# A change to a kernel

A Trainium2 kernel in raw Bass. Each change is traced through the code before it is run; then its result is given, and at the end why.

## The inputs

From the reference program:

~~~python
D_MODEL = 1024
BATCH = 1
SEQ = 1024
DEPTH = 2
DEC_BATCH = 8
DEC_SEQ = 16
PAST_LEN = 512
CHUNK = 64
EPS = 1e-6
N_AB = (DEPTH + 1) // 2
N_C = DEPTH // 2
DN_HEADS = 8
DN_DK = 64
DN_DV = 64
CONV_W = 4
DN_QKV = DN_HEADS * (2 * DN_DK + DN_DV)
GLA_HEADS = 8
GLA_DK = 32
GLA_DV = 64
GLA_RANK = 16
GLA_NORMALIZER = 16.0
AB_SIZES = (DN_HEADS * DN_DK, DN_HEADS * DN_DK, DN_HEADS * DN_DV,
            DN_HEADS, DN_HEADS, DN_HEADS * DN_DV,
            GLA_HEADS * GLA_DK, GLA_HEADS * GLA_DK, GLA_HEADS * GLA_DV,
            GLA_RANK, GLA_HEADS * GLA_DV)
AB_IN = sum(AB_SIZES)
AB_MIX = DN_HEADS * DN_DV + GLA_HEADS * GLA_DV
C_HEADS = 16
C_HD = 64
C_BAND_CHUNKS = 8
C_PAST = C_BAND_CHUNKS * CHUNK
C_BAND = C_PAST + CHUNK
MAX_REL = 128
D_FF = ((8 * D_MODEL // 3 + 255) // 256) * 256
kernel_name = 'hybrid_streaming_gdn_gla_chunkattn_step'
~~~

The reference program's inputs, by name, type and shape:

~~~text
x_prompt: float32 [1, 1024, 1024]
x_sample: float32 [8, 16, 1024]
state_dn_conv: float32 [1, 8, 3, 1536]
state_dn: float32 [1, 8, 8, 64, 64]
state_gla: float32 [1, 8, 8, 32, 64]
cache_c_k: float32 [1, 8, 512, 16, 64]
cache_c_v: float32 [1, 8, 512, 16, 64]
ab_norm: float32 [1, 1024]
ab_w_in: float32 [1, 1024, 3616]
dn_conv_w: float32 [1, 4, 1536]
dn_a_log: float32 [1, 8]
dn_dt_bias: float32 [1, 8]
dn_out_norm: float32 [1, 64]
gla_gk_w2: float32 [1, 16, 256]
gla_gk_b: float32 [1, 256]
gla_out_norm: float32 [1, 64]
ab_w_out: float32 [1, 1024, 1024]
c_norm: float32 [1, 1024]
c_w_qkv: float32 [1, 1024, 3072]
c_rel_bias: float32 [1, 16, 257]
c_w_out: float32 [1, 1024, 1024]
ffn_norm: float32 [2, 1024]
ffn_w_gu: float32 [2, 1024, 5632]
ffn_w_down: float32 [2, 2816, 1024]
final_norm: float32 [1024]
~~~

## The kernel

This version passes the check below. Parts that the changes do not touch are left out, as marked.

~~~python
from contextlib import ExitStack, contextmanager
import numpy as np
import concourse.bass as bass
from concourse import mybir
F32 = mybir.dt.float32
F32R = mybir.dt.float32r
U8 = mybir.dt.uint8
ALU = mybir.AluOpType
ACT = mybir.ActivationFunctionType
AX_X = mybir.AxisListType.X
ds = bass.ds
P = 128
D = 1024
KT = D // P
LP, BS, LS = 1024, 8, 16
T = LP + BS * LS
NT = T // P
NPT = LP // P
G, GN = 3, T // 3
H, DK = 8, 64
GK = 32
# ... lines 22 to 31 left out
FF = 2816
# ... lines 33 to 35 left out
LEVELS = [1, 2, 4, 8, 16, 32, 64]
RL = 384
NMISC = 48
SBUF_END = 229344
def shape_constants():
    a = np.arange(P)
    row, col = a[:, None], a[None, :]
# ... lines 43 to 58 left out
    up = [(row // (2 * s) == col // (2 * s)) & (row % (2 * s) < s) & (col % (2 * s) >= s) for s in LEVELS]
# ... lines 60 to 75 left out
class Env:
    def __init__(self, nc, dram):
        self.nc, self.d = nc, dram
        self.top = ExitStack()
        self.scr = {}
        self.times = {}
# ... lines 82 to 84 left out
    def stage(self):
        before = self.nc.snapshot_sems()
        with ExitStack() as ctx:
            yield ctx
        self.nc.clear_and_free_semaphores(self.nc.allocated_since(before))
        self.nc.all_engine_barrier()
    def at(self, name, shape, offset, dt=F32):
        return self.nc.alloc_sbuf_tensor_at(self.own(name), shape, dt, offset=offset)
    def place(self):
        return -(-self.nc.sbuf_base // 32) * 32
# ... lines 95 to 97 left out
    def sb(self, ctx, name, shape, dt=F32):
        return ctx.enter_context(self.nc.sbuf_tensor(self.own(name), shape, dt))
    def sem(self, ctx, *names):
        out = [self.nc.alloc_semaphore(name=self.own(x)) for x in names]
        return out if len(out) > 1 else out[0]
    def split(self, ctx, name):
        return tuple(self.sb(ctx, f"{name}_{part}", [P, KT, T], F32R) for part in ("high", "low"))
    def keep_warm(self, count, bank=7):
        for _ in range(count):
            self.nc.tensor.matmul(self.PS[:, bank, :], self.ident, self.cf[:, 0:512], start=True, stop=True)
    def dram(self, name, shape, kind="Internal"):
        self.scr[name] = self.nc.dram_tensor(f"{name}_dram", shape, F32, kind=kind).ap()
        return self.scr[name]
class Part:
    def __init__(self, sync, gpsimd, tensor, scalar, vector, credits):
        self.sync, self.gpsimd, self.tensor, self.scalar, self.vector = sync, gpsimd, tensor, scalar, vector
        self.credits = credits
def together(e, ctx, *parts):
    block = ctx.enter_context(e.nc.Block())
    @block.sync
    def _(sp):
# ... lines 119 to 124 left out
    def _(pool):
# ... lines 126 to 130 left out
    def _(pe):
# ... lines 132 to 136 left out
    def _(act):
# ... lines 138 to 142 left out
    def _(dve):
# ... lines 144 to 147 left out
def load_norm(e, hT, wraw, ws):
    nc, d, PS, xT, ident = e.nc, e.d, e.PS, e.xT, e.ident
    kept_cols = e.cf.shape[1]
    hi, lo = hT
# ... lines 152 to 156 left out
    at = list(e.gain_of).index("ab") * KT
# ... lines 158 to 160 left out
    row, rt = e.mix_row, e.mix_by_token
    with e.stage() as ctx:
# ... lines 163 to 187 left out
        def _(sp):
# ... lines 189 to 213 left out
        def _(pe):
            def spread_group(j):
                pe.wait_ge(inverted, j + 1)
                if j == 1:
                    pe.wait_ge(gains_kept, 1)
                if j == 2:
                    pe.wait_ge(row_kept, 1)
                for n in range(TPG):
                    t = j * TPG + n
                    m = nc.tensor.matmul(row_bank(j)[:, n * P:(n + 1) * P], bc(rt[:, t:t + 1], (P, P)), ident,
                                         start=True, stop=True)
                m.then_inc(spread, 1)
# ... lines 226 to 243 left out
        def _(act):
# ... lines 245 to 270 left out
        def _(dve):
            def low_part(t):
                dve.wait_ge(high, t + 1)
                nc.vector.tensor_tensor(lo[:, :, tile(t)], gained[:, t % 2], hi[:, :, tile(t)], ALU.subtract).then_inc(low, 1)
# ... lines 275 to 278 left out
            for t in range(NT):
                dve.wait_ge(turned, 2 * t + 2)
                nc.vector.tensor_copy(xT[:, 4:8, tile(t)], half(t, 1)).then_inc(kept_second, 1)
                if t >= 2:
                    dve.wait_ge(low, t - 1)
# ... lines 284 to 297 left out
        def _(pool):
# ... lines 299 to 301 left out
            for s in range(2):
# ... lines 303 to 305 left out
                nc.gpsimd.tensor_tensor(ws[:, s, 1], wraw[:, s], ws[:, s, 0], ALU.subtract).then_inc(w_low, 1)
def product_split(nc, PS, banks, w, src, kts, between=None):
    last = len(kts) - 1
    for n, k in enumerate(kts):
        if between and n in between:
            between[n]()
        (wh, wl) = w(k)
        for p, j in [(p, j) for p in range(3) for j in range(G)]:
            sh, sl = src(k, j)
            m = nc.tensor.matmul(PS[:, banks + j, 0:GN], wl if p == 2 else wh, sl if p == 1 else sh,
                                 start=(n == 0 and p == 0), stop=(n == last and p == 2))
    return m
def split_tile(e, pool, i, s, raw, ws, w_in, mm, high, split, ahead=0):
# ... lines 319 to 322 left out
    e.nc.gpsimd.tensor_copy(ws[:, s, 0], raw[:, s]).then_inc(high, 1)
    pool.wait_ge(high, n + 1)
    e.apart(pool)
    e.nc.gpsimd.tensor_tensor(ws[:, s, 1], raw[:, s], ws[:, s, 0], ALU.subtract).then_inc(split, 1)
def parts(hT):
# ... lines 328 to 333 stand in the diff
        self.e, self.nc, self.PS, self.xT = e, e.nc, e.PS, e.xT
        self.gain, self.hT = e.gains[:, at:at + KT], hT
        self.row, self.by_token = e.norm_row, e.norm_by_token
        self.eps = e.sb(ctx, "norm_eps", [P, 1])
        (self.eps_set, self.summed, self.rooted, self.inverted, self.spread, self.kept, self.high, self.low) = e.sem(
            ctx, "norm_eps_set", "norm_summed", "norm_rooted", "norm_inverted", "norm_spread", "norm_row_kept", "hT_high",
            "hT_low")
    def bank(self, j):
        return self.PS[:, 7 - j % 2, 0:GN]
    def sums(self, pe):
        for t in range(NT):
            m = self.nc.tensor.matmul(self.PS[:, 6, t:t + 1], self.row[:, t * P:(t + 1) * P], self.e.ones[:, 0:1],
                                      start=True, stop=True)
        m.then_inc(self.summed, 1)
    def spread_group(self, pe, j):
        pe.wait_ge(self.inverted, 1)
        if j >= 2:
            pe.wait_ge(self.kept, j - 1)
        for n in range(GN // P):
            t = j * (GN // P) + n
            m = self.nc.tensor.matmul(self.bank(j)[:, n * P:(n + 1) * P], bc(self.by_token[:, t:t + 1], (P, P)),
# ... lines 355 to 361 stand in the diff
    def root(self, act):
        act.wait_ge(self.eps_set, 1)
        act.wait_ge(self.summed, 1)
        self.nc.scalar.activation(self.by_token[:], self.PS[:, 6, 0:NT], ACT.Sqrt, scale=1.0 / D, bias=self.eps[:, 0:1]
                                  ).then_inc(self.rooted, 1)
    def keep_group(self, act, j):
        act.wait_ge(self.spread, j + 1)
        self.nc.scalar.copy(self.row[:, j * GN:(j + 1) * GN], self.bank(j)).then_inc(self.kept, 1)
    def set_eps(self, dve):
# ... lines 371 to 377 stand in the diff
        dve.wait_ge(self.high, j * KT + k + 1)
        self.nc.vector.scalar_tensor_tensor(out=self.hT[1][:, k, c], in0=self.xT[:, k, c], scalar=self.gain[:, k:k + 1],
                                            in1=self.hT[0][:, k, c], op0=ALU.mult, op1=ALU.subtract).then_inc(self.low, 1)
    def invert(self, dve):
        dve.wait_ge(self.rooted, 1)
        self.nc.vector.reciprocal(self.by_token[:], self.by_token[:]).then_inc(self.inverted, 1)
def ffn(e, ctx, w_gu, w_down, hT, norm, raw, w, room, wd, act_t, seam=None, follow=None):
    nc, d, PS, xT, ident = e.nc, e.d, e.PS, e.xT, e.ident
# ... lines 386 to 392 stand in the diff
    rawd = room[:, 0:2 * D].rearrange("p (s c) -> p s c", s=2)
    sg = room[:, 2 * D:2 * D + T]
    gu_split, hi_done = (seam.gu_split, seam.hi_done) if seam else e.sem(ctx, "gu_split", "w_hi_done")
    (g_in, u_in, d_in, d_split, gu_mm, down_mm, gate_scaled, silu_done, silu_scaled, multiplied, act_hi, act_lo,
     x_added, x_squared, sq_added) = e.sem(
        ctx, "w_gate_in", "w_up_in", "w_down_in", "down_split", "gu_mm", "down_mm", "gate_scaled",
        "silu_done", "silu_scaled", "multiplied", "act_hi", "act_lo", "x_added", "x_squared", "x_sq_added")
# ... lines 400 to 406 left out
    else:
        next_in = [e.sem(ctx, f"next_w_in{n}") for n in range(2)]
        squares = [room[:, 0:T], sg]
    A, B = 0, 3
    PIECES, BANKS = G * KT, 5
    DOWN0, ADDED0 = FC * KT, 8 + (FC - 1) * KT
    def group(j):
        return slice(j * GN, (j + 1) * GN)
    def y_bank(t, h):
        return PS[:, 6 + h if t < 2 * TPG + 1 else 2 * (t - 2 * TPG - 1) + h, :]
    def sync(sp):
        def gate_up(i, f):
            for s in range(2):
                if not isinstance(i, int) or f:
                    sp.wait_ge(gu_split, i * 4 + f * 2 + s - 1)
                sp.dma_start(raw[:, s], wv[:, :, ds(i * 256 + s * FF + f * P, P)]).then_inc(gu_in[s], 16)
# ... lines 423 to 430 stand in the diff
            gate_up(i + 1, 0)
        gate_up(FC - 1, 1)
        down(FC - 1)
# ... lines 434 to 442 left out
        else:
            sp.wait_ge(gu_split, 4 * FC)
            for n in range(2):
                sp.dma_start(raw[:, n], follow.view[:, :, n * P:(n + 1) * P]).then_inc(next_in[n], 16)
    def gpsimd(pool):
        p = nc.gpsimd
        def gate_up(i, f):
            for s in range(2):
                pool.wait_ge(gu_in[s], (i * 2 + f + 1 - ahead) * 16)
                pool.wait_ge(gu_mm, i * 4 + f * 2 + s + 1)
                e.apart(pool)
                p.tensor_copy(w[:, s, 0], raw[:, s]).then_inc(hi_done, 1)
                pool.wait_ge(hi_done, i * 5 + 2 * f + s + 1)
                e.apart(pool)
                p.tensor_tensor(w[:, s, 1], raw[:, s], w[:, s, 0], ALU.subtract).then_inc(gu_split, 1)
        def down(i):
# ... lines 459 to 461 left out
            p.tensor_copy(wd[:, 0], rawd).then_inc(hi_done, 1)
            pool.wait_ge(hi_done, i * 5 + 5)
            e.apart(pool)
            p.tensor_tensor(wd[:, 1], rawd, wd[:, 0], ALU.subtract).then_inc(d_split, 1)
        def split_next(n):
            pool.wait_ge(next_in[n], 16)
            pool.wait_ge(gu_mm, 4 * FC + n + 1)
            p.tensor_copy(w[:, n, 0], raw[:, n]).then_inc(follow.w_high, 1)
            pool.wait_ge(follow.w_high, n + 1)
            p.tensor_tensor(w[:, n, 1], raw[:, n], w[:, n, 0], ALU.subtract).then_inc(follow.w_low, 1)
        def add_square(n):
            pool.wait_ge(x_squared, n + 1)
            if n > 1:
                pool.wait_ge(sq_added, n - 1)
            p.tensor_tensor(row[:], row[:], squares[n % 2], ALU.add).then_inc(sq_added, 1)
        def add_square_piece(j, n):
            pool.wait_ge(x_squared, j * KT + n + 1)
# ... lines 479 to 486 stand in the diff
            gate_up(i + 1, 0)
        gate_up(FC - 1, 1)
        down(FC - 1)
# ... lines 490 to 493 left out
        else:
            split_next(0)
            split_next(1)
            follow.load(pool)
# ... lines 498 to 504 stand in the diff
                    pe.wait_ge((gate_scaled, multiplied)[s], i * 2 + 1)
                elif isinstance(i, int) and i == 0:
# ... lines 507 to 520 stand in the diff
                seam.wait_group(pe, j)
                for k in range(KT):
                    pe.wait_ge(norm.low, j * KT + k + 1)
                    if j == G - 1 and k == KT // 2:
                        seam.wait_squares(pe)
                        norm.sums(pe)
                    for p in range(3):
                        m = nc.tensor.matmul(PS[:, A + j, 0:GN], w[:, 0, int(p == 2), k], parts(hT)(k, j)[int(p == 1)],
                                             start=(k == 0 and p == 0), stop=(k == KT - 1 and p == 2))
            m.then_inc(gu_mm, 1)
        def spread_all():
            for j in range(G):
# ... lines 533 to 539 stand in the diff
            pe.wait_ge(d_split, i + 2)
            pe.wait_ge(act_lo, i * 2 + 3)
            for n in range(KT):
                if n < 2:
# ... lines 544 to 547 left out
                product_split(nc, PS, (A, B)[n % 2], lambda k: (wd[:, 0, k, c], wd[:, 1, k, c]),
                              parts((act_t[:, 0], act_t[:, 1])), range(2)).then_inc(down_mm, 1)
        def down_piece(j, n):
# ... lines 551 to 553 left out
            cols = slice(n * P, (n + 1) * P)
# ... lines 555 to 560 left out
        def y_sums(j):
            pe.wait_ge(sq_added, (j + 1) * (KT - 1))
            if j:
                pe.wait_ge(y_rooted, j)
            for t in range(j * TPG, (j + 1) * TPG):
                m = nc.tensor.matmul(PS[:, 5, t:t + 1], row[:, t * P:(t + 1) * P], e.ones[:, 0:1], start=True, stop=True)
            m.then_inc(y_summed, 1)
        def y_turn(t, h):
            pe.wait_ge(gained, (t // TPG + 1) * KT)
            if 0 < t < 2 * TPG + 1:
                pe.wait_ge((y_kept_a, y_kept_d)[h], t)
            for k in range(4):
                m = pe.transpose(y_bank(t, h)[:, k * P:(k + 1) * P], xT[:, 4 * h + k, t * P:(t + 1) * P], ident)
# ... lines 574 to 585 stand in the diff
            down(i - 1, i * 2 + 1)
            gate_up(i, 1)
        if not final:
            down(FC - 1, FC * 2)
        else:
# ... lines 591 to 602 left out
            y_turn(2 * TPG, 1)
            pe.wait_ge(x_added, ADDED0 + PIECES)
            for t in range(2 * TPG + 1, NT):
                y_turn(t, 0)
# ... lines 607 to 619 stand in the diff
            for f in range(2):
                act.wait_ge(gate_scaled, i * 2 + f + 2)
                nc.scalar.activation(sg, sg, ACT.Silu).then_inc(silu_done, 1)
                act.wait_ge(multiplied, i * 2 + f + 2)
                act.wait_ge(down_mm, (i + 1) * KT)
                nc.scalar.copy(act_t[:, 0, f], sg).then_inc(act_hi, 1)
        def square(n):
# ... lines 627 to 629 left out
            if n > 2:
                act.wait_ge(sq_added, n - 2)
            nc.scalar.activation(row[:] if n == 0 else squares[n % 2], xT[:, n], ACT.Square).then_inc(x_squared, 1)
        def square_piece(j, n):
            act.wait_ge(x_added, ADDED0 + j * KT + n + 1)
            if n and (j or n > 2):
                act.wait_ge(sq_added, j * (KT - 1) + max(n - 2, 0))
            x = xT[:, n, group(j)]
            nc.scalar.activation(part[:, n % 2] if n else row[:, group(j)], x, ACT.Square).then_inc(x_squared, 1)
            act.wait_ge(x_squared, j * KT + n + 1)
            nc.scalar.activation(x, x, ACT.Copy, scale=final_gain[:, n:n + 1]).then_inc(gained, 1)
# ... lines 641 to 653 left out
        act.wait_ge(gu_split, 4 * FC)
        act.wait_ge(d_split, FC + 1)
        if not final:
            act.wait_ge(gu_mm, 4 * FC + 2)
# ... lines 658 to 672 left out
    def vector(dve):
# ... lines 674 to 682 left out
        def activation(i, f, between=None):
            dve.wait_ge(gu_mm, i * 4 + f * 2 + 3)
            dve.wait_ge(act_lo, i * 2 + f + 1)
            nc.vector.tensor_tensor(groups(sg), groups(row[:]), PS[:, A:A + G, 0:GN], ALU.mult).then_inc(gate_scaled, 1)
            dve.wait_ge(silu_done, i * 2 + f + 2)
            nc.vector.tensor_tensor(sg, sg, row[:], ALU.mult).then_inc(silu_scaled, 1)
            dve.wait_ge(silu_scaled, i * 2 + f + 1)
            dve.wait_ge(gu_mm, i * 4 + f * 2 + 4)
            nc.vector.tensor_tensor(groups(sg), groups(sg), PS[:, B:B + G, 0:GN], ALU.mult).then_inc(multiplied, 1)
            if between:
                between()
            dve.wait_ge(act_hi, i * 2 + f + 1)
            nc.vector.tensor_tensor(act_t[:, 1, f], sg, act_t[:, 0, f], ALU.subtract).then_inc(act_lo, 1)
        def add_piece(j, n):
            dve.wait_ge(down_mm, DOWN0 + j * KT + n + 1)
            x = xT[:, n, group(j)]
            nc.vector.tensor_tensor(x, x, PS[:, (j * KT + n) % BANKS, 0:GN], ALU.add).then_inc(x_added, 1)
# ... lines 700 to 703 left out
        def keep_y(t):
            dve.wait_ge(y_turned, 2 * t + 2)
            dve.wait_ge(y_inverted, t // TPG + 1)
            if t >= 3:
# ... lines 708 to 721 stand in the diff
        with dve.Fori(1, FC) as i:
            activation(i, 0, lambda: add(i - 1))
            activation(i, 1)
        if not final:
            follow.norm.set_eps(dve)
            add(FC - 1, lambda n: follow.norm.low_part(dve, n))
            follow.norm.low_part(dve, KT - 1)
        else:
# ... lines 730 to 736 left out
                if j:
                    keep_y(j * TPG - 1)
            y_invert(G - 1)
            for t in range(2 * TPG, NT):
# ... lines 741 to 746 stand in the diff
    def act_credits(act):
        act.sem_inc(silu_done, 1)
    def dve_credits(dve):
        dve.sem_inc(x_added, 8)
        dve.sem_inc(act_lo, 1)
        dve.sem_inc(multiplied, 1)
        dve.sem_inc(gate_scaled, 1)
    if not final:
        def wait_bank(pe, s):
            pe.wait_ge(x_added, ADDED0 + KT - 1 + s)
        def wait_squares(pe):
            pe.wait_ge(sq_added, KT - 1)
        def wait_room(eng):
            eng.wait_ge(down_mm, (FC + 1) * KT)
        follow.wait_bank, follow.wait_squares, follow.wait_room = wait_bank, wait_squares, wait_room
    return Part(sync, gpsimd, tensor, scalar, vector,
                {"gpsimd": pool_credits, "tensor": pe_credits, "scalar": act_credits, "vector": dve_credits})
class Follow:
    def __init__(self, norm, view, w_high, w_low, load):
        self.norm, self.view, self.w_high, self.w_low, self.load = norm, view, w_high, w_low, load
        self.wait_bank = self.wait_squares = self.wait_room = None
class Seam:
    def __init__(self, gu_split, hi_done, wait_group, wait_squares, wait_last):
        self.gu_split, self.hi_done = gu_split, hi_done
        self.wait_group, self.wait_squares, self.wait_last = wait_group, wait_squares, wait_last
def project_add(e, ctx, w, src, pair, ws, raw, sq, next_view, next_raw, norm):
    nc, PS, xT, row = e.nc, e.PS, e.xT, e.norm_row
    wv = w.rearrange("(k p) n -> p k n", p=P)
    hi, lo = pair
    in0, in1, high, split, src_high, src_low, mm, mm_part, added, squared, sq_added, gu_split, hi_done = e.sem(
        ctx, "w_in0", "w_in1", "w_high", "w_low", "src_high", "src_low", "out_mm", "out_mm_part", "out_added", "x_squared",
        "x_sq_added", "gu_split", "w_hi_done")
    next_in = [e.sem(ctx, f"next_w_in{n}") for n in range(2)]
    w_in = [in0, in1]
    LAST = KT - 1
    def sync(sp):
        for s in range(2):
            sp.dma_start(raw[:, s], wv[:, :, s * P:(s + 1) * P]).then_inc(w_in[s], 16)
        with sp.Fori(1, KT // 2) as i:
            for s in range(2):
                sp.wait_ge(split, i * 2 - 1 + s)
                sp.dma_start(raw[:, s], wv[:, :, ds(i * 256 + s * P, P)]).then_inc(w_in[s], 16)
# ... lines 789 to 802 left out
    def tensor(pe):
        def multiply(i, s, first=False):
            pe.wait_ge(split, i * 2 + s + 1)
            pe.wait_ge(added, i * 2 + s + 1)
            def weights(k):
                if first:
                    pe.wait_ge(src_low, k + 1)
                return ws[:, s, 0, k], ws[:, s, 1, k]
# ... lines 811 to 892 left out
    def wait_last(pe):
        pe.wait_ge(added, KT + 1 + G)
# ... lines 895 to 897 left out
def conv_projection(e, hT, wraw, ws, rest_raw):
    nc, d, PS, ident = e.nc, e.d, e.PS, e.ident
    wv = d["ab_w_in"][0].rearrange("(k p) n -> p k n", p=P)
    rows = e.scr["qkv"].rearrange("(t p) c -> p t c", p=P)
    W = 4
    NS = BS * (W - 1)
    with e.stage() as ctx:
# ... lines 905 to 908 left out
        raw = e.sb(ctx, "conv_raw", [P, 2, LP + W - 1])
# ... lines 910 to 928 left out
        def _(sp):
# ... lines 930 to 945 left out
        def _(pool):
# ... lines 947 to 991 left out
        def _(pe):
# ... lines 993 to 1039 left out
        def _(act):
# ... lines 1041 to 1068 left out
        def _(dve):
# ... lines 1070 to 1111 left out
            def sums(i, s):
                n = i * 2 + s
                dve.wait_ge(squared, n + 3)
                nc.vector.reduce_sum(e.ss[:, :, ds(n * 2, 2)], sq[:, s].rearrange("p (t h c) -> p t h c", t=NT, h=2),
                                     AX_X).then_inc(ss_done, 1)
            row = e.mix_row
# ... lines 1118 to 1131 left out
def rest_projection(e, hT, raw, out, ws_first):
    nc, d, PS, ident, misc = e.nc, e.d, e.PS, e.ident, e.misc
# ... lines 1134 to 1140 left out
    with e.stage() as ctx:
# ... lines 1142 to 1148 left out
        at = e.sb(ctx, "a_tail", [P, NT, H])
        ax = e.sb(ctx, "a_biased", [P, NT, H])
        ab = e.sb(ctx, "ab_tok", [P, NT, 2 * H])
        w_high, w_low, mm, copied = e.sem(ctx, "w_high", "w_low", "rest_mm", "rest_copied")
# ... lines 1153 to 1163 left out
        def weights(b, x, k):
            if b % 2:
                return ws_odd[:, x, k]
            return ws_first[:, x, k] if k < KH else ws_second[:, x, k - KH]
# ... lines 1168 to 1174 left out
        def _(pool):
# ... lines 1176 to 1193 left out
        def _(sp):
# ... lines 1195 to 1204 left out
        def _(pe):
# ... lines 1206 to 1239 left out
        def _(act):
# ... lines 1241 to 1276 left out
        def _(dve):
# ... lines 1278 to 1305 left out
class Tally:
    def __init__(self, sem, per):
        self.sem, self.per = sem, per
# ... lines 1309 to 1311 left out
def recurrences(e, ctx, at_, ahead):
    nc, d, PS, ident, c = e.nc, e.d, e.PS, e.ident, e.const
    qkv, rest = e.scr["qkv"], e.scr["rest"]
# ... lines 1315 to 1317 left out
    B = P // Q
# ... lines 1319 to 1325 left out
    def at(h):
        return h % 2 * 4 + h // 2
# ... lines 1328 to 1397 left out
    turned, tready = tally("qk_turned", 3), tally("qkT_ready", 3)
# ... lines 1399 to 1540 left out
    def gpsimd(pool):
# ... lines 1542 to 1554 left out
        def scale(k):
# ... lines 1556 to 1612 left out
        mm = nc.tensor.matmul
# ... lines 1614 to 1754 left out
        def sample_reads(src, states, nrows, bank, first=False):
# ... lines 1756 to 1978 left out
    def scalar(act):
# ... lines 1980 to 2021 left out
        def gla_keep(k):
            gla_turned.wait(act, k)
            pairs_mm.wait(act, k - 2)
            nc.scalar.activation(gqt[:, k % 2], PS[:, 3, 0:2 * P].rearrange("p (m t) -> p m t", m=2), ACT.Copy,
                                 scale=float(GK) ** -0.5)
# ... lines 2027 to 2157 left out
    def vector(dve):
# ... lines 2159 to 2212 left out
        def place(k, r):
            pairs_mm.wait(dve, k, r + 1)
            if r == 0:
                go_mm.wait(dve, k - 2)
            to = ga[:, k % 2].rearrange("p (h m) t -> p h m t", m=2)
            jobs = (rounds_s if sample(k) else rounds_p)[r]
            ga_put.wait(dve, k if r else -1, r)
            for x, j in enumerate(jobs):
                if x:
                    dve.wait_ge(ga_half, firsts(k, r) + 1)
                src = PS[:, 4:8, x * 256:(x + 1) * 256].rearrange("p h (m t) -> p h m t", m=2)
                if j == NL - 1:
                    y = v.tensor_copy(to[0:64, :, :, 64:P], src[0:64, :, :, 64:P])
                elif j == NL - 2:
                    for b in (0, 2):
                        y = v.tensor_copy(to[quad(b), :, :, quad(b + 1)], src[quad(b), :, :, quad(b + 1)])
                else:
                    mask = c("up")[:, j * P:(j + 1) * P].rearrange("p (a b t) -> p a b t", a=1, b=1)
                    y = v.copy_predicated(to, bc(mask, (P, 4, 2, P)), src)
                y.then_inc(ga_put.sem if x == len(jobs) - 1 else ga_half, 1)
# ... lines 2233 to 2397 left out
    ahead.done = Done(rows_stored, read, banks_read, stored)
    return Part(sync, gpsimd, tensor, scalar, vector,
                dict(gpsimd=nothing, tensor=nothing, scalar=nothing, vector=nothing))
class Done:
    def __init__(self, rows_stored, read, banks_read, stored):
        self.rows_stored, self.read, self.banks_read, self.stored = rows_stored, read, banks_read, stored
class Ahead:
    def __init__(self, load_rows, load_gains, load_weights, turn, square, root, high, weight, sums, gate, low):
        self.load_rows, self.load_gains, self.load_weights = load_rows, load_gains, load_weights
# ... lines 2407 to 2416 stand in the diff
    rows = e.at("mix_rows", [P, 2, WIDTH], at_["mix_rows"])
    gate = e.at("gate_rows", [P, 2, WIDTH], at_["gate_rows"])
    sq = e.at("o_sq", [P, WIDTH], at_["o_sq"])
    part = e.at("x_sq", [P, 2, GN], at_["x_sq"])
    gain = e.at("head_gains", [P, 2], at_["head_gains"])
    ss = e.at("o_ss", [P, 2, NH], at_["o_ss"])
    eps = e.at("o_eps", [P, 1], at_["o_eps"])
    o_in, gate_in = e.sem(ctx, "o_in0", "o_in1"), e.sem(ctx, "gate_in0", "gate_in1")
# ... lines 2425 to 2434 stand in the diff
    def group(j):
        return slice(j * GN, (j + 1) * GN)
    def tiles(j):
# ... lines 2438 to 2445 left out
    def load_rows(sp, t):
        ahead.done.rows_stored(sp, t)
        if t >= 2:
            sp.wait_ge(turned, 2 * (t - 1))
        sp.dma_start(rows[:, t % 2], e.scr["o"][t * P:(t + 1) * P]).then_inc(o_in[t % 2], 16)
        if t >= 2:
            sp.wait_ge(gated, t - 1)
        sp.dma_start(gate[:, t % 2], e.scr["rest"][t * P:(t + 1) * P, 0:2].rearrange("t g c -> t (g c)")
                     ).then_inc(gate_in[t % 2], 16)
    def load_gains(sp):
        for m, head_gain in enumerate((d["dn_out_norm"], d["gla_out_norm"])):
            for r in range(P // DK):
                sp.dma_start(gain[r * DK:(r + 1) * DK, m:m + 1], head_gain.rearrange("n c -> c n")).then_inc(gain_in, 16)
# ... lines 2459 to 2461 left out
    def turn(pe, t):
        pe.wait_ge(gated, t + 1)
        if t in (TPG, TPG + 1):
            ahead.done.banks_read(pe)
        for h in range(2):
            if 0 < t < TPG:
                pe.wait_ge(low, (t - 1) * 2 + h + 1)
            elif t >= TPG + 2:
                pe.wait_ge(low, (t - 2) * 2 + h + 1)
            for k in range(4):
                m = pe.transpose(turned_bank(t, h)[:, k], rows[:, t % 2, (h * 4 + k) * P:(h * 4 + k + 1) * P], ident)
            m.then_inc(turned, 1)
# ... lines 2474 to 2483 left out
    def root(act, t):
        act.wait_ge(eps_set, 1)
        act.wait_ge(summed, t + 1)
        nc.scalar.activation(ss[:, t % 2], ss[:, t % 2], ACT.Sqrt, scale=1.0 / DK, bias=eps[:, 0:1]).then_inc(rooted, 1)
    def high_part(act, t):
        if t == 0:
            act.wait_ge(gain_in, 16 * 4)
        if t == TPG:
            ahead.done.read(act)
            ahead.done.banks_read(act)
            ahead.done.stored(act)
        for h in range(2):
            act.wait_ge(turned, 2 * t + h + 1)
            nc.scalar.activation(oT_half(hi, t, h), turned_bank(t, h), ACT.Copy, scale=gain[:, h:h + 1]).then_inc(high, 1)
    def sums(dve, t):
        if t == 0:
            nc.vector.memset(eps[:], EPS).then_inc(eps_set, 1)
        dve.wait_ge(squared, t + 1)
        nc.vector.reduce_sum(ss[:, t % 2], heads(sq[:]), AX_X).then_inc(summed, 1)
    def norm_gate(dve, t):
# ... lines 2504 to 2512 left out
        nc.vector.tensor_tensor(rows[:, s], rows[:, s], gate[:, s], ALU.mult).then_inc(gated, 1)
    def low_part(dve, t):
        for h in range(2):
            if t == 0:
                dve.wait_ge(gain_in, 16 * 4)
            dve.wait_ge(high, 2 * t + h + 1)
            nc.vector.scalar_tensor_tensor(out=oT_half(lo, t, h), in0=turned_bank(t, h), scalar=gain[:, h:h + 1],
                                           in1=oT_half(hi, t, h), op0=ALU.mult, op1=ALU.subtract).then_inc(low, 1)
    ahead = Ahead(load_rows, load_gains, load_weights, turn, square_o, root, high_part, weight, sums, norm_gate, low_part)
    def sync(sp):
        load_rows(sp, TPG)
        load_rows(sp, TPG + 1)
        for n in range(KT):
            sp.wait_ge(w_low, min(n + 2, KT))
# ... lines 2527 to 2537 stand in the diff
                pe.wait_ge(w_low, n + 1)
            if n == 0:
                pe.wait_ge(low, 2 * TPG * (j + 1))
            if j * KT + n >= 3:
                pe.wait_ge(added, j * KT + n - 2)
            for k in range(KT):
                for p in range(3):
                    m = nc.tensor.matmul(product_bank(j, n), w_lo[n][:, k] if p == 2 else w_hi[n][:, k],
                                         (lo if p == 1 else hi)[:, j, k], start=(k == 0 and p == 0),
                                         stop=(k == KT - 1 and p == 2))
            m.then_inc(mm, 1)
        for j in range(G):
            for n in range(KT):
# ... lines 2551 to 2557 stand in the diff
            if n == 0:
                out = e.norm_row[:, group(j)]
            else:
                if j or n >= 3:
# ... lines 2562 to 2567 stand in the diff
            for n in range(KT):
                if j + 1 < G and n in (1, 3, 5):
                    square_o(act, tiles(j + 1)[n // 2])
                    root(act, tiles(j + 1)[n // 2])
# ... lines 2572 to 2577 stand in the diff
            dve.wait_ge(mm, j * KT + n + 1)
            if j == 0:
                dve.wait_ge(x_in[n], 16)
            x = xT[:, n, group(j)]
            tt_(x, x, product_bank(j, n), ALU.add).then_inc(added, 1)
        def add_square(j, n):
            dve.wait_ge(x_squared, j * KT + n + 1)
            if n > 1:
# ... lines 2586 to 2591 stand in the diff
                if t is not None and n % 2:
                    sums(dve, t)
                add(j, n)
                if n > 1:
                    add_square(j, n - 1)
                if j and n == 0:
                    add_square(j - 1, KT - 1)
                if t is not None:
                    if n % 2:
# ... lines 2601 to 2607 stand in the diff
                dict(gpsimd=nothing, tensor=nothing, scalar=nothing, vector=nothing)), ahead
def middle_places(x, row, high, low, rest, consts, decays):
    at_ = {}
    def stack(at, *items):
        for name, size in items:
            at_[name] = at
# ... lines 2614 to 2635 left out
def qkv_projection(e, ctx, hT, norm, wraw, ws, wv_first, cols):
    nc, d, PS, ident = e.nc, e.d, e.PS, e.ident
    wv = d["c_w_qkv"][0].rearrange("(k p) n -> p k n", p=P)
    qk, vr = e.scr["qk"], e.scr["v"]
# ... lines 2640 to 2644 left out
    w_high, w_low, w0, w1, mm, kept, turned, kcopied, st0, st1, kst0, kst1 = e.sem(
# ... lines 2646 to 2659 left out
    follow = Follow(norm, wv, w_high, w_low, load)
# ... lines 2661 to 2698 left out
    def tensor(pe):
        def multiply(i, s, first=False, between=None):
            pe.wait_ge(w_low, i * 2 + s + 1)
            pe.wait_ge(kept, i * 2 + s + 1)
            def weights(k):
                if first:
                    pe.wait_ge(norm.low, k + 1)
                return ws[:, s, 0, k], ws[:, s, 1, k]
# ... lines 2707 to 2715 left out
        def sums():
            follow.wait_squares(pe)
            norm.sums(pe)
# ... lines 2719 to 2783 left out
def v_projection(e, hT, w_first, raw, w_tiles):
    nc, d, PS = e.nc, e.d, e.PS
# ... lines 2786 to 2788 left out
    with e.stage() as ctx:
# ... lines 2790 to 2795 left out
        in0, in1, w_high, w_low, mm, copied, s0, s1 = e.sem(
            ctx, "wv_in0", "wv_in1", "w_high", "w_low", "v_mm", "v_copied", "v_out0", "v_out1")
# ... lines 2798 to 2805 left out
        def _(pool):
# ... lines 2807 to 2821 left out
        def _(dve):
# ... lines 2823 to 2825 left out
        def _(sp):
# ... lines 2827 to 2843 left out
        def _(pe):
# ... lines 2845 to 2857 left out
        def _(act):
# ... lines 2859 to 2865 left out
def attention(e, oT):
    nc, d, PS, ident, c = e.nc, e.d, e.PS, e.ident, e.const
# ... lines 2868 to 2898 left out
    place = [engine_of[:n + 1].count(engine_of[n]) for n in range(len(engine_of))]
    with e.stage() as ctx:
# ... lines 2901 to 2934 left out
        def _(sp):
# ... lines 2936 to 2956 left out
        def _(pe):
# ... lines 2958 to 3059 left out
        def _(act):
# ... lines 3061 to 3087 left out
        def _(pool):
# ... lines 3089 to 3121 left out
        def _(dve):
# ... lines 3123 to 3135 left out
            def invert(g):
                for hp in range(2):
                    dve.wait_ge(prob_exp[hp], g + 1)
                if g >= 2:
                    dve.wait_ge(chunk_turned, chunk_of["probs", g - 2, chunks(step(g - 2)[1]) - 1] + 1)
                    dve.wait_ge(o_kept, g - 1)
                v.reciprocal(rs[:, g % 2], sm[:, g % 2]).then_inc(sum_inv, 1)
# ... lines 3143 to 3211 left out
def build_program(nc, d, where, widths):
    e = Env(nc, d)
    with e.top as top:
# ... lines 3215 to 3218 left out
        e.PS = top.enter_context(nc.psum_tensor("PS", [P, 8, 512], F32))
# ... lines 3220 to 3228 left out
        e.gain_of = {"ab": d["ab_norm"][0], "ffn0": d["ffn_norm"][0], "c": d["c_norm"][0], "ffn1": d["ffn_norm"][1],
                     "final": d["final_norm"]}
        e.gains = e.sb(top, "gains", [P, len(e.gain_of) * KT])
# ... lines 3232 to 3236 left out
        spots = [SBUF_END - sum(sizes[n:]) for n in range(len(held))]
# ... lines 3238 to 3245 left out
            wraw = e.sb(ctx, "w_raw_tiles", [P, 2, KT, P])
            ws = e.sb(ctx, "w_split_tiles", [P, 2, 2, KT, P], F32R)
            with ExitStack() as first:
                e.xT = e.sb(first, "xT", [P, KT, T])
# ... lines 3250 to 3255 left out
        spot = e.place()
        e.xT = e.sb(top, "xT", [P, KT, T])
        row = e.place()
        e.norm_row = e.sb(top, "norm_row", [P, T])
        e.norm_by_token = e.sb(top, "norm_by_token", [P, NT])
        gu_view = d["ffn_w_gu"][1].rearrange("(k p) n -> p k n", p=P)
# ... lines 3262 to 3270 stand in the diff
                w = e.sb(inner, "w_split_tiles", [P, 2, 2, KT, P], F32R)
                room = e.sb(inner, "ffn_room", [P, 2 * D + T])
                held = e.place()
                w_v = e.sb(inner, "w_v_first", [P, 2, KT, 512], F32R)
                e.sb(inner, "ffn_act_end", [P, 2 * 2 * D + 2 * 2 * T - 2 * KT * 512], F32R)
                with e.stage() as first:
# ... lines 3277 to 3287 stand in the diff
            hT = e.split(ctx, "hT")
            w = e.sb(ctx, "w_split_tiles", [P, 2, 2, KT, P], F32R)
            room = oT[:].rearrange("p k t -> p (k t)")
            used = 2 * D + T + 3 * D
            raw = room[:, used:used + 2 * D].rearrange("p (s k c) -> p s k c", s=2, k=KT)
            sq = room[:, 2 * D + T:2 * D + 3 * T].rearrange("p (s t) -> p s t", s=2)
            with e.stage() as last:
                first_raw = e.at("w_out_raw", [P, 2, KT, P], e.place())
                wd = e.sb(last, "w_down_split", [P, 2, 2, D], F32R)
                act_t = e.sb(last, "ffn_act_split", [P, 2, 2, T], F32R)
                norm = Normed(e, last, "ffn1", hT)
                out, seam = project_add(e, last, d["c_w_out"][0], oT, hT, w, first_raw, sq,
# ... lines 3300 to 3321 left out
~~~

## The check

Each version is built for the chip and then run in the instruction-level simulator with its race detector on. The run must end, and the outputs must be finite and agree with the reference within bounds. A version can fail by a data race, a semaphore race, a deadlock, NaN or inf, wrong values, a read of memory that it has not written, or a refusal by the build. The simulator fills memory that was never written with NaN and refuses most reads of bytes that still belong to an earlier tile.

## Change 1, to the kernel above

~~~diff
--- before.py
+++ after.py
@@ -328,6 +328,15 @@
     return lambda k, j: (hT[0][:, k, j * GN:(j + 1) * GN], hT[1][:, k, j * GN:(j + 1) * GN])
 def groups(ap):
     return ap.rearrange("p (g n) -> p g n", g=G)
+class ByGroup:
+    def __init__(self, tensor):
+        self.all = tensor[:].rearrange("p k t -> p (k t)").rearrange("p (g k t) -> p g k t", g=G, k=KT)
+    def __getitem__(self, key):
+        if len(key) == 2:
+            return self.all[:, :, key[1]]
+        _, k, c = key
+        j = c.start // GN
+        return self.all[:, j, k, c.start - j * GN:c.stop - j * GN]
 class Normed:
     def __init__(self, e, ctx, gain, hT):
         at = list(e.gain_of).index(gain) * KT
@@ -355,7 +364,7 @@
                                       self.e.ident, start=True, stop=True)
         m.then_inc(self.spread, 1)
     def high_part(self, act, k):
-        self.nc.scalar.activation(self.hT[0][:, k], self.xT[:, k], ACT.Copy, scale=self.gain[:, k:k + 1]).then_inc(self.high, 1)
+        self.nc.scalar.activation(self.hT[0][:, k], groups(self.xT[:, k]), ACT.Copy, scale=self.gain[:, k:k + 1]).then_inc(self.high, 1)
     def high_piece(self, act, j, k):
         c = slice(j * GN, (j + 1) * GN)
         self.nc.scalar.activation(self.hT[0][:, k, c], self.xT[:, k, c], ACT.Copy, scale=self.gain[:, k:k + 1]).then_inc(self.high, 1)
@@ -371,7 +380,7 @@
         self.nc.vector.memset(self.eps[:], EPS).then_inc(self.eps_set, 1)
     def low_part(self, dve, k):
         dve.wait_ge(self.high, k + 1)
-        self.nc.vector.scalar_tensor_tensor(out=self.hT[1][:, k], in0=self.xT[:, k], scalar=self.gain[:, k:k + 1],
+        self.nc.vector.scalar_tensor_tensor(out=self.hT[1][:, k], in0=groups(self.xT[:, k]), scalar=self.gain[:, k:k + 1],
                                             in1=self.hT[0][:, k], op0=ALU.mult, op1=ALU.subtract).then_inc(self.low, 1)
     def low_piece(self, dve, j, k):
         c = slice(j * GN, (j + 1) * GN)
@@ -386,7 +395,7 @@
     wv = w_gu.rearrange("(k p) n -> p k n", p=P)
     final = follow is None
     TPG = GN // P
-    ahead = int(seam is not None)
+    ahead = 1
     row, by_token = e.norm_row, e.norm_by_token
     at = list(e.gain_of).index("final") * KT
     final_gain = e.gains[:, at:at + KT]
@@ -423,8 +432,6 @@
         def down(i):
             sp.wait_ge(d_split, i + 1)
             sp.dma_start(rawd, w_down[ds(i * 256, 256)].rearrange("(k p) n -> p k n", p=P)).then_inc(d_in, 16)
-        if not ahead:
-            gate_up(0, 0)
         with sp.Fori(0, FC - 1) as i:
             gate_up(i, 1)
             down(i)
@@ -479,8 +486,6 @@
             if n > 1:
                 pool.wait_ge(sq_added, j * (KT - 1) + n - 1)
             p.tensor_tensor(row[:, group(j)], row[:, group(j)], part[:, n % 2], ALU.add).then_inc(sq_added, 1)
-        if not ahead:
-            gate_up(0, 0)
         with pool.Fori(0, FC - 1) as i:
             gate_up(i, 1)
             down(i)
@@ -498,7 +503,7 @@
             for n in range(1, KT):
                 add_square(n)
     def tensor(pe):
-        def gate_up(i, f, first=False):
+        def gate_up(i, f):
             for s, banks in enumerate((A, B)):
                 pe.wait_ge(gu_split, i * 4 + f * 2 + s + 1)
                 if f == 0:
@@ -507,14 +512,11 @@
                     pe.wait_ge((gate_scaled, multiplied)[s], 2)
                 else:
                     pe.wait_ge(x_added, i * KT + 7 + s)
-                def weights(k):
-                    if first and s == 0:
-                        pe.wait_ge(norm.low, k + 1)
-                    return w[:, s, 0, k], w[:, s, 1, k]
-                product_split(nc, PS, banks, weights, parts(hT), range(KT)).then_inc(gu_mm, 1)
-                if first and s == 0:
-                    for j in range(G):
-                        norm.spread_group(pe, j)
+                product_split(nc, PS, banks, lambda k: (w[:, s, 0, k], w[:, s, 1, k]), parts(hT), range(KT)).then_inc(gu_mm, 1)
+        def prepared_gate():
+            pe.wait_ge(gu_split, 1)
+            product_split(nc, PS, A, lambda k: (w[:, 0, 0, k], w[:, 0, 1, k]), parts(hT), range(KT),
+                          {KT // 2: lambda: norm.sums(pe)}).then_inc(gu_mm, 1)
         def first_gate():
             pe.wait_ge(gu_split, 1)
             for j in range(G):
@@ -533,7 +535,8 @@
                 norm.spread_group(pe, j)
         def first_up():
             pe.wait_ge(gu_split, 2)
-            seam.wait_last(pe)
+            if seam:
+                seam.wait_last(pe)
             product_split(nc, PS, B, lambda k: (w[:, 1, 0, k], w[:, 1, 1, k]), parts(hT), range(KT), {3: spread_all}
                           ).then_inc(gu_mm, 1)
         def down(i, after):
@@ -574,12 +577,9 @@
             m.then_inc(y_turned, 1)
         if seam:
             first_gate()
-            first_up()
         else:
-            e.keep_warm(2)
-            norm.sums(pe)
-            e.keep_warm(4)
-            gate_up(0, 0, True)
+            prepared_gate()
+        first_up()
         gate_up(0, 1)
         with pe.Fori(1, FC) as i:
             gate_up(i, 0)
@@ -607,13 +607,7 @@
                 y_turn(t, 1)
             y_sums(G - 1)
     def scalar(act):
-        if seam:
-            norm.root(act)
-        else:
-            for k in range(KT):
-                norm.high_part(act, k)
-                if k == 1:
-                    norm.root(act)
+        norm.root(act)
         for j in range(G):
             norm.keep_group(act, j)
         with act.Fori(0, FC) as i:
@@ -708,14 +702,9 @@
                 dve.wait_ge(y_out[t % 3], 16 * (t // 3))
             nc.vector.tensor_scalar(tok[:, t % 3, 512:D], y_bank(t, 1), by_token[:, t:t + 1], None, ALU.mult
                                     ).then_inc(y_kept_d, 1)
-        if seam:
-            norm.invert(dve)
-        else:
+        if not seam:
             norm.set_eps(dve)
-            for k in range(KT):
-                norm.low_part(dve, k)
-                if k == 1:
-                    norm.invert(dve)
+        norm.invert(dve)
         dve.wait_ge(norm.kept, G)
         activation(0, 0)
         activation(0, 1)
@@ -741,6 +730,9 @@
                 keep_y(t)
     def pool_credits(pool):
         pool.sem_inc(d_split, 1)
+        if not seam:
+            pool.sem_inc(gu_split, 2)
+            pool.sem_inc(hi_done, 2)
     def pe_credits(pe):
         pe.sem_inc(gu_mm, 2)
         pe.sem_inc(down_mm, KT)
@@ -2407,10 +2399,12 @@
         self.turn, self.square, self.root, self.high, self.weight = turn, square, root, high, weight
         self.sums, self.gate, self.low = sums, gate, low
         self.done = None
-def mixer_out(e, ctx, hT, at_):
+def mixer_out(e, ctx, hT, at_, next_view, next_raw, next_w):
     nc, d, PS, ident, xT = e.nc, e.d, e.PS, e.ident, e.xT
     NH, WIDTH, TPG = 2 * H, 2 * H * DK, GN // P
-    hi, lo = [x[:].rearrange("p k t -> p (k t)").rearrange("p (g k t) -> p g k t", g=G, k=KT) for x in hT]
+    hi, lo = [x.all for x in hT]
+    next_at = list(e.gain_of).index("ffn0") * KT
+    next_gain = e.gains[:, next_at:next_at + KT]
     wv = d["ab_w_out"][0].rearrange("(k p) n -> p k n", p=P)
     w_hi = [e.at("w_mix_high", [P, KT, P], at_["w_mix"][2 * n], F32R) for n in range(KT)]
     w_lo = [e.at("w_mix_low", [P, KT, P], at_["w_mix"][2 * n + 1], F32R) for n in range(KT)]
@@ -2425,10 +2419,11 @@
     w_in = [e.sem(ctx, f"w_in{n}") for n in range(KT)]
     x_in = [e.sem(ctx, f"x_in{n}") for n in range(KT)]
     (gain_in, eps_set, squared, summed, rooted, inverted, normed, gated, turned, high, low, w_high, w_low,
-     mm, added, x_squared, sq_added) = e.sem(
+     mm, added, x_squared, sq_added, next_high, next_split, h_high, h_low) = e.sem(
         ctx, "head_gain_in", "o_eps_set", "o_squared", "o_summed", "o_rooted", "o_inverted", "o_normed",
         "o_gated", "o_turned", "oT_high", "oT_low", "w_high", "w_low", "out_mm", "out_added", "x_squared",
-        "x_sq_added")
+        "x_sq_added", "next_w_high", "next_w_low", "hT_high", "hT_low")
+    next_in = [e.sem(ctx, f"next_w_in{n}") for n in range(2)]
     w_raw = xT[:].rearrange("p k t -> p (k t)")[:, 0:KT * D].rearrange("p (n k c) -> p n k c", n=KT, k=KT)
     def heads(ap):
         return ap.rearrange("p (h v) -> p h v", v=DK)
@@ -2527,11 +2522,24 @@
             sp.dma_start(xT[:, n], e.scr["xT"][n * P:(n + 1) * P]).then_inc(x_in[n], 16)
         for t in range(TPG + 2, NT):
             load_rows(sp, t)
+        sp.wait_ge(turned, 2 * NT)
+        for n in range(2):
+            sp.dma_start(next_raw[:, n], next_view(n)).then_inc(next_in[n], 16)
         ahead.done.stored(sp)
     def gpsimd(pool):
         for n in range(KT):
             pool.wait_ge(w_high, n + 1)
             nc.gpsimd.tensor_tensor(w_lo[n][:], w_raw[:, n], w_hi[n][:], ALU.subtract).then_inc(w_low, 1)
+        for n in range(2):
+            pool.wait_ge(next_in[n], 16)
+            if n == 0:
+                pool.wait_ge(gated, NT)
+            else:
+                pool.wait_ge(summed, NT)
+                pool.wait_ge(mm, 2 * KT + 1)
+            nc.gpsimd.tensor_copy(next_w[:, n, 0], next_raw[:, n]).then_inc(next_high, 1)
+            pool.wait_ge(next_high, n + 1)
+            nc.gpsimd.tensor_tensor(next_w[:, n, 1], next_raw[:, n], next_w[:, n, 0], ALU.subtract).then_inc(next_split, 1)
     def tensor(pe):
         def product(j, n):
             if j == 0:
@@ -2551,7 +2559,7 @@
                 product(j, n)
                 if j + 1 < G and n in (2, 4, 6):
                     turn(pe, tiles(j + 1)[n // 2 - 1])
-        e.keep_warm(2, 3)
+        e.keep_warm(4, 3)
     def scalar(act):
         def square(j, n):
             act.wait_ge(added, j * KT + n + 1)
@@ -2562,6 +2570,10 @@
                     act.wait_ge(sq_added, j * (KT - 1) + max(n - 2, 0))
                 out = part[:, n % 2]
             nc.scalar.activation(out, xT[:, n, group(j)], ACT.Square).then_inc(x_squared, 1)
+        def next_high_part(j, k):
+            act.wait_ge(mm, (j + 1) * KT)
+            act.wait_ge(added, j * KT + k + 1)
+            nc.scalar.activation(hi[:, j, k], xT[:, k, group(j)], ACT.Copy, scale=next_gain[:, k:k + 1]).then_inc(h_high, 1)
         for n in range(1, KT):
             weight(act, n)
         for j in range(G):
@@ -2572,6 +2584,10 @@
                 square(j, n)
                 if j + 1 < G and n in (2, 4, 6):
                     high_part(act, tiles(j + 1)[n // 2 - 1])
+                if j:
+                    next_high_part(j - 1, n)
+        for k in range(KT):
+            next_high_part(G - 1, k)
     def vector(dve):
         tt_ = nc.vector.tensor_tensor
         def add(j, n):
@@ -2586,6 +2602,10 @@
                 dve.wait_ge(sq_added, j * (KT - 1) + n - 1)
             acc = e.norm_row[:, group(j)]
             tt_(acc, acc, part[:, n % 2], ALU.add).then_inc(sq_added, 1)
+        def next_low_part(j, k):
+            dve.wait_ge(h_high, j * KT + k + 1)
+            nc.vector.scalar_tensor_tensor(out=lo[:, j, k], in0=xT[:, k, group(j)], scalar=next_gain[:, k:k + 1],
+                                           in1=hi[:, j, k], op0=ALU.mult, op1=ALU.subtract).then_inc(h_low, 1)
         for j in range(G):
             for n in range(KT):
                 t = tiles(j + 1)[(n - 1) // 2] if j + 1 < G and 0 < n < 7 else None
@@ -2601,7 +2621,14 @@
                         norm_gate(dve, t)
                     else:
                         low_part(dve, t)
+                if j and n:
+                    next_low_part(j - 1, n - 1)
+                if n == 0 and j == G - 1:
+                    next_low_part(0, KT - 1)
         add_square(G - 1, KT - 1)
+        next_low_part(1, KT - 1)
+        for k in range(KT):
+            next_low_part(G - 1, k)
     def nothing(eng):
         return None
     return Part(sync, gpsimd, tensor, scalar, vector,
@@ -3262,9 +3289,13 @@
         with ExitStack() as ctx:
             high = e.place()
             hT = e.split(ctx, "hT")
+            by_group = tuple(ByGroup(x) for x in hT)
             at_ = middle_places(spot, row, high, high + 4 * KT * T, e.place(), spots[0], spots[-1])
             with e.stage() as middle:
-                out, ahead = mixer_out(e, middle, hT, at_)
+                first_view = d["ffn_w_gu"][0].rearrange("(k p) n -> p k n", p=P)
+                out, ahead = mixer_out(e, middle, by_group, at_, lambda n: first_view[:, :, n * FF:n * FF + P],
+                                       e.at("w_raw_tiles", [P, 2, KT, P], e.place()),
+                                       e.at("w_split_tiles", [P, 2, 2, KT, P], e.place() + 8 * KT * P, F32R))
                 together(e, middle, recurrences(e, middle, at_, ahead), out)
             with ExitStack() as inner:
                 raw = e.sb(inner, "w_raw_tiles", [P, 2, KT, P])
@@ -3277,11 +3308,11 @@
                     wd = e.at("w_down_split", [P, 2, 2, D], held, F32R)
                     act_t = e.at("ffn_act_split", [P, 2, 2, T], held + 4 * 4 * D, F32R)
                     cols = room[:, 0:2 * T].rearrange("p (s t) -> p s t", s=2)
-                    norm = Normed(e, first, "ffn0", hT)
-                    qk, follow = qkv_projection(e, first, hT, Normed(e, first, "c", hT), raw, w, w_v, cols)
-                    up = ffn(e, first, d["ffn_w_gu"][0], d["ffn_w_down"][0], hT, norm, raw, w, room, wd, act_t, None, follow)
+                    norm = Normed(e, first, "ffn0", by_group)
+                    qk, follow = qkv_projection(e, first, by_group, Normed(e, first, "c", by_group), raw, w, w_v, cols)
+                    up = ffn(e, first, d["ffn_w_gu"][0], d["ffn_w_down"][0], by_group, norm, raw, w, room, wd, act_t, None, follow)
                     together(e, first, up, qk)
-                v_projection(e, hT, w_v, raw, w)
+                v_projection(e, by_group, w_v, raw, w)
         with ExitStack() as ctx:
             oT = e.sb(ctx, "attention_oT", [P, KT, T])
             attention(e, oT)
~~~

### Trace

1. Hunks in order.
   - `ByGroup` views an `[P, KT, T]` tensor as `[g, k, t]`. `Normed.high_part`/`low_part` read `groups(xT[:, k])`.
   - `ffn`: `ahead = 1`; the `gate_up(0, 0)` calls leave `sync` and `gpsimd`. `prepared_gate` replaces the first gate, and `first_up` now serves both forms. The high/low loops leave `scalar` and `vector`. `pool_credits` adds 2 to `gu_split` and 2 to `hi_done` without a seam.
   - `mixer_out`: new arguments, `next_gain`, semaphores `next_high, next_split, h_high, h_low, next_in`, two weight DMAs, a Pool split into `next_w`, `next_high_part`/`next_low_part` over `hi`/`lo`, and `keep_warm(4, 3)`.
   - `build_program`: `by_group`, two `e.at` tensors after `hT`, `by_group` passed on.

2. `ByGroup` shapes. T = 1152 and GN = 384, so KT·T = 9216 = 3·8·384. `hT[:, k]` gives `all[:, :, k]`, shape [P, 3, 384], equal to `groups(xT[:, k])`. `parts` asks `[:, k, j*384:(j+1)*384]`, giving `all[:, j, k, 0:384]`. A 128-column tile never crosses a group, since 384 = 3·128. `Normed(e, last, "ffn1", hT)` keeps the plain tensor: would `high_part` then mismatch [P, 1152] against [P, 3, 384]? In the printed lines `high_part` is no longer called by `ffn` for its own norm, `low_part` is called only on `follow.norm`, and the last `ffn` has no follow. No mismatch there. How `v_projection` indexes `hT` is left out.

3. Is `hi` overwritten while PE reads it? `next_high_part(j, k)` waits `mm >= (j+1)*KT`. For group 0 that is 8, the end of all eight products of group 0; group 1 needs 16; group 2 needs 24. `product(j, n)` reads only `(lo|hi)[:, j, k]`. The x read waits `added >= j*8+k+1`, the exact add of that piece. `next_low_part` waits `h_high`, which Act raises after its own `mm` wait, so `lo` is covered transitively. Closed.

4. Counts of `h_high`. Act issues (0,0..7) while j = 1, (1,0..7) while j = 2, then (2,0..7): 24 increments in index order. DVE at j=1, n=1 runs (0,0) waiting 1; at n=7 runs (0,6) waiting 7; at j=2, n=0 runs (0,7) waiting 8; at n=1 runs (1,0) waiting 9; after the loop (1,7) waits 16 and (2,0..7) wait 17..24. All 24 low pieces are written once.

5. Can Act and DVE block each other? At (1,1) DVE needs `h_high` 1, which Act gives at (1,0) after `square(1,0)`, needing `added` 9; DVE added that at (1,0). At (1,2) DVE does `low_part` of tile 6, needing Act's `high_part` at n=2, which needs `added` 11 (already issued) and PE's turn of tile 6, which needs `gated` 7 from DVE at (1,1). Act's preceding `next_high_part(0,1)` needs `mm` 8 and `added` 2. At (2,3) `square` waits `sq_added` 2·7+1 = 15, given by `add_square(2,1)` at DVE (2,2), which needs `x_squared` 18 from Act (2,1). In the tail `next_high_part(2,0)` needs `mm` 24, and PE's last product needs `added` 21, which DVE reaches at (2,4), not held by Act's tail. No cycle.

6. The prefetch memory. `next_raw` is 2·8·128·4 = 8192 bytes at `e.place()`, and `next_w` 16384 bytes begins 8192 later. `middle_places` receives the same `e.place()` as its `rest`; its items are left out, so the overlap cannot be formed. The waits match items by size: `turned >= 2*NT` = 18 fits `rows` (8192 bytes), with every transpose having read it; `gated >= 9` fits `gate` (8192), lying under `next_w[:, 0]`; `summed >= 9` fits `sq` (4096), and `mm >= 17` fits a mixer weight of index 0, whose last reader is product (2,0). Nothing printed contradicts this pairing.

7. Do those waits get met? Tile 8's turn is at PE (1,6), so `turned` is 18 then, and SP has by that point issued all `load_rows`. Pool waits `next_in[n] >= 16`, one DMA per semaphore and a full count; the Trainium skill's DMA page says the full count means the data landed. Pool's `next_high` 1, 2 guards its own read after write, as the GPSIMD page asks for cross-core reads. `mm` 17 does not depend on Pool's later work.

8. Who writes what `ffn` reads first? `inner` allocates `raw` and then `w` directly after `hT`: offsets base and base+8192, as the `e.at` calls used. The source is `n*FF:n*FF+P`, equal to `ds(i*256 + s*FF + f*P, P)` at i=f=0. `w[:, s, 0/1]` holds high/low in both. Both tensors have the same type, F32R. The stage's barrier separates writer and reader. `next_gain` selects `ffn0`, the gain the removed norm applied.

9. Semaphores in `ffn`. `gu_split` starts at 2: SP (0,1) waits 1 and 2; Pool's splits make 3 and 4; SP (1,0) waits 3 and 4. `hi_done` starts at 2: Pool (0,1) waits 3, 4, then down waits 5, and (1,0) waits 6, 7. `gu_in` first waits `(0+1+1-1)*16` = 16, the first DMA of this stage, then 32. `gu_mm` has credit 2; `prepared_gate` makes 3, releasing Pool's overwrite of `w[:, 0]`; `first_up` makes 4, releasing `w[:, 1]`. The credits come from the same engine that later raises these semaphores, as with the existing `d_split`.

10. Removed waits. The `norm.low` waits covered `hT` written within the stage; it is now written before the barrier. The first gate's wait on `gate_scaled` or `multiplied` was met by credits over banks nobody had used in the stage; banks 0-2 and 3-5 are still fresh. `set_eps` remains without a seam and precedes `invert`. `norm.sums` writes bank 6 inside a group on banks 0-2, so its start flags leave those bits alone by the PSUM page.

11. The spread sits at k-step 3 of `first_up`. It waits `inverted`, which needs `rooted`, `summed` from the gate and `eps_set`. For j=2 it waits `kept` 1, from Act. `spread_group(1)` uses bank 6 only after the root has read it. DVE waits `kept` 3 before `activation(0, 0)`, and nothing earlier on PE waits on that activation. `norm_row` gets its last `add_square(2,7)` in the mixer stage.

12. `keep_warm(4, 3)` only repeats the same writes to bank 3 at the same queue position, adding no new pair.

13. Weighing: no printed line yields a race, a wrong count or a cycle. The riskiest new access is the prefetch into `next_raw`/`next_w` over live mixer buffers; `turned >= 2*NT`, `gated`/`summed >= NT` and `mm >= 2*KT + 1` close it as far as the layout is visible. A hidden layout mismatch would appear as a race. The forecast is a pass.

Verdict before the run: it passes the check (chance of passing: 82 in 100).

### Result

The version read memory that it had not written, or went out of bounds.

~~~text
RuntimeError: Attempt to read data for sbuf tensor w_split_tiles_3 (id: 138) accessed memory that's potentially conflicting with
  - w_split_tiles_2_2752 (line 92, 
~~~

## Trying a fix

The message says that a read through `w_split_tiles_3` met bytes still held by a `w_split_tiles_2` tensor, allocated at line 92; the rest is cut. Line 92 is likely the return of `at`, so the holder is the `e.at("w_split_tiles", ...)` tensor that change 1 hands to `mixer_out`. Pool writes `next_w[:, n, 0]` and `next_w[:, n, 1]` through it. `inner` then makes a second tensor, `w = e.sb(inner, "w_split_tiles", ...)`, at the same address, base plus 8·KT·P = 8192 bytes. `prepared_gate` reads `w[:, 0, 0, k]` before anything has written through that second tensor. Step 8 compared addresses and values, not tensors. A repair needs one tensor for writer and reader. Keeping the `e.at` tensor and leaving the `e.sb` call as a bare reservation moves nothing. The raw pair needs no mending: `ffn` loads `raw` by DMA before Pool reads it.

~~~diff
--- before.py
+++ after.py
@@ -3294,11 +3294,11 @@
             with e.stage() as middle:
                 first_view = d["ffn_w_gu"][0].rearrange("(k p) n -> p k n", p=P)
+                w = e.at("w_split_tiles", [P, 2, 2, KT, P], e.place() + 8 * KT * P, F32R)
                 out, ahead = mixer_out(e, middle, by_group, at_, lambda n: first_view[:, :, n * FF:n * FF + P],
-                                       e.at("w_raw_tiles", [P, 2, KT, P], e.place()),
-                                       e.at("w_split_tiles", [P, 2, 2, KT, P], e.place() + 8 * KT * P, F32R))
+                                       e.at("w_raw_tiles", [P, 2, KT, P], e.place()), w)
                 together(e, middle, recurrences(e, middle, at_, ahead), out)
             with ExitStack() as inner:
                 raw = e.sb(inner, "w_raw_tiles", [P, 2, KT, P])
-                w = e.sb(inner, "w_split_tiles", [P, 2, 2, KT, P], F32R)
+                e.sb(inner, "w_split_tiles", [P, 2, 2, KT, P], F32R)
                 room = e.sb(inner, "ffn_room", [P, 2 * D + T])
                 held = e.place()
~~~

`prepared_gate` and `first_up` now read through the tensor that Pool wrote in the mixer stage, and Pool's later splits, the projections and `v_projection` use it as well. Addresses, the space total and all semaphore counts stay as they were; the bare reservation follows the pattern of `ffn_act_end`. The remaining risk is a later fault that the early stop hid, such as a count in `ffn` or the indexing in left-out lines. A pass is the likelier outcome. Chance of passing: 85 in 100.

The patched version passed the check.

The run confirms that one tensor for Pool's writes and PE's reads satisfies the check; the patched version was not run on a chip. Addresses, engine instructions and waits are the same as in the failing version, so the patch quiets the check and leaves the program's data movement as it was. It gives up no overlap and no part of the change.

## Why change 1 failed

The rule that decides the case is the check's own: the simulator refuses most reads of bytes that still belong to an earlier tile, this one among them. Before the change `ffn` called `gate_up(0, 0)` in `sync` and `gpsimd`, so Pool wrote `w` through the tensor that PE then read.

On a chip. By the code both tensors start 8192 bytes after the same base, with one shape and type, and the stage ends in a barrier, so a chip would likely read the intended bytes: the objection is the checker's. Not run on a chip.

The trace in hindsight. Step 8 went wrong. It asked who writes what `ffn` reads and was content with "offsets base and base+8192, as the `e.at` calls used" and "Both tensors have the same type, F32R". The tensor's identity was never tested, although the stated check refuses most reads of bytes that belong to an earlier tile, and the diff removes the first write through the reader's own tensor.

Step 13 repeated the error by ranking the overlap with mixer buffers as the riskiest access. It looked for danger in timing and layout, while the handover across the stage boundary fails this check on any schedule.

The counts in steps 4 and 9 stand on recount, and the patched version leaves those waits unchanged.

To carry over. When a prefetch moves into an earlier stage and the consumer's own first write is removed, check under this simulator that producer and consumer use the same tensor object, or that the consumer's own tensor is written before it is read; the same address, shape and type are not enough for it.
